# A change to a kernel

A Trainium2 kernel in raw Bass. Each change is traced through the code before it is run; then its result is given, and at the end why.

## The inputs

From the reference program:

~~~python
D_MODEL = 1024
BATCH = 1
SEQ = 256
DEPTH = 2
CHUNK = 64
N_MIXERS = 3
ROPE_THETA = 500000.0
EPS = 1e-6
NEG = -1e30
SWA_HEADS = 16
SWA_KV_HEADS = 2
SWA_HEAD_DIM = 64
SWA_WINDOW = 128
SWA_WINDOW_CHUNKS = SWA_WINDOW // CHUNK
SWA_ROT_DIM = SWA_HEAD_DIM // 4
SWA_QKV_DIM = (SWA_HEADS + 2 * SWA_KV_HEADS) * SWA_HEAD_DIM
SSM_D_INNER = 2 * D_MODEL
SSM_HEAD_DIM = 64
SSM_HEADS = SSM_D_INNER // SSM_HEAD_DIM
SSM_GROUPS = 8
SSM_STATE = 128
SSM_CONV = 4
SSM_BLOCK = CHUNK
SSM_CONV_DIM = SSM_D_INNER + 2 * SSM_GROUPS * SSM_STATE
SSM_IN_DIM = SSM_D_INNER + SSM_CONV_DIM + SSM_HEADS
MLA_HEADS = 16
MLA_Q_RANK = 768
MLA_KV_RANK = 256
MLA_NOPE_DIM = 64
MLA_ROPE_DIM = 32
MLA_V_DIM = 64
MLA_Q_BLOCK = 128
MLA_DOWN_DIM = MLA_Q_RANK + MLA_KV_RANK + MLA_ROPE_DIM
D_FF = 3584
N_EXPERTS = 8
TOP_K = 2
kernel_name = 'hybrid_swa_ssd_mla_moe_trunk'
~~~

The reference program's inputs, by name, type and shape:

~~~text
x: float32 [1, 256, 1024]
positions: int32 [1, 256]
ln_mix: float32 [2, 1024]
ln_ffn: float32 [2, 1024]
ln_final: float32 [1024]
swa_w_qkv: float32 [1, 1024, 1280]
swa_b_qkv: float32 [1, 1280]
swa_sinks: float32 [1, 16]
swa_w_o: float32 [1, 1024, 1024]
ssm_w_in: float32 [1, 1024, 6176]
ssm_conv_w: float32 [1, 4, 4096]
ssm_conv_b: float32 [1, 4096]
ssm_dt_bias: float32 [1, 32]
ssm_a_log: float32 [1, 32]
ssm_d: float32 [1, 32]
ssm_norm: float32 [1, 2048]
ssm_w_out: float32 [1, 2048, 1024]
mla_w_down: float32 [0, 1024, 1056]
mla_q_norm: float32 [0, 768]
mla_kv_norm: float32 [0, 256]
mla_w_uq: float32 [0, 768, 1536]
mla_w_ukv: float32 [0, 256, 2048]
mla_w_o: float32 [0, 1024, 1024]
ffn_w_gu: float32 [1, 1024, 7168]
ffn_w_down: float32 [1, 3584, 1024]
moe_w_router: float32 [1, 1024, 8]
moe_w_gu: float32 [1, 8, 1024, 7168]
moe_w_down: float32 [1, 8, 3584, 1024]
~~~

## The kernel

This version passes the check below. Parts that the changes do not touch are left out, as marked.

~~~python
import math
from contextlib import ExitStack
import numpy as np
import concourse.bass as bass
from concourse import mybir
ALU = mybir.AluOpType
ACT = mybir.ActivationFunctionType
F32 = mybir.dt.float32
F32R = mybir.dt.float32r
I32 = mybir.dt.int32
AXX = mybir.AxisListType.X
AXXY = mybir.AxisListType.XY
P = 128
T = 256
TT = T // P
D = 1024
KD = D // P
EPS = 1e-6
CH = 64
HEADS, KV, HD = 16, 2, 64
PAIRS = HEADS // 2
QKV = (HEADS + 2 * KV) * HD
ROT = HD // 4
NF = ROT // 2
THETA = 500000.0
FF = 3584
KF = FF // P
NJ = FF // 512
WIDE = [2] * (NJ // 2) + [NJ % 2]
FIRST = [8 * j for j in range(len(WIDE))]
ALIGN = 512
DI = 2 * D
KI = DI // P
G, REP, N = 8, 4, 128
SH = G * REP
CONV = 4
CT = (DI + 2 * G * N) // P
E = 8
RING = 6
SPLIT = 3
AHEAD = 3
HI = 6
LEAD = 4
FAR = 4096.0
SLOT = 2048
LAYER_CHUNKS = 6 * NJ
def build(nc, x, positions, ln_mix, ln_ffn, ln_final, swa_w_qkv, swa_b_qkv, swa_sinks, swa_w_o,
          ssm_w_in, ssm_conv_w, ssm_conv_b, ssm_dt_bias, ssm_a_log, ssm_d, ssm_norm, ssm_w_out,
          ffn_w_gu, ffn_w_down, moe_w_router, moe_w_gu, moe_w_down, out):
    ctx = ExitStack()
    def sb(name, shape, dt=F32):
        align = ALIGN if math.prod(shape[1:]) >= ALIGN // 4 else 32
        return ctx.enter_context(nc.sbuf_tensor(name, shape, dt, align_bytes=align))
    def sem(name):
        return ctx.enter_context(nc.semaphore(name))
    with ctx:
        def block_of(w, k0, k, a, n):
            return w.rearrange("(k p) n -> p k n", p=P)[:, k0:k0 + k, a:a + n]
        def halves(w, a, n):
            return [[(block_of(w, k0, 4, a, n), 4, 0, n)] for k0 in (0, 4)]
        B0, C0 = DI + DI, DI + DI + G * N
        stream = []
        for a, n in ((1024, 256), (0, 512), (512, 512)):
            stream += halves(swa_w_qkv[0], a, n)
        for half in range(2):
            for a in (0, 512):
                stream.append(halves(swa_w_o[0], a, 512)[half])
        for j in range(NJ):
            stream += halves(ffn_w_gu[0], j * 512, 512) + halves(ffn_w_gu[0], FF + j * 512, 512)
        for c in range(KF // 2):
            stream.append([(block_of(ffn_w_down[0], 2 * c, 2, 0, D), 2, 0, D)])
        for a in range(0, DI, 512):
            stream += halves(ssm_w_in[0], a, 512)
        for g in range(G):
            for k0 in (0, 4):
                stream.append([(block_of(ssm_w_in[0], k0, 4, DI + 256 * g, 256), 4, 0, 256),
                               (block_of(ssm_w_in[0], k0, 4, B0 + 128 * g, 128), 4, 256, 128),
                               (block_of(ssm_w_in[0], k0, 4, C0 + 128 * g, 128), 4, 384, 128)])
        for c in range(KI // 2):
            stream.append([(block_of(ssm_w_out[0], 2 * c, 2, 0, D), 2, 0, D)])
        QKV0, WO0, FGU0 = 0, 6, 10
        FDN0 = FGU0 + 4 * NJ
        Z0 = FDN0 + KF // 2
        GR0, SO0, MOE0 = Z0 + 8, Z0 + 8 + 2 * G, Z0 + 8 + 2 * G + KI // 2
        assert len(stream) == MOE0 and MOE0 % RING == 0 and LAYER_CHUNKS % RING == 0
        def phase(**shapes):
            with ExitStack() as held:
                return [held.enter_context(nc.sbuf_tensor(name, [P, *s[0]], s[1], align_bytes=ALIGN))[:]
                        for name, s in shapes.items()]
        ring = sb("ring", [P, RING, SLOT])
        w_lo = sb("w_lo", [P, SPLIT, SLOT], F32R)
        _, hT, hT_hi, hT_lo = phase(w_hi_dense=((SPLIT, SLOT), F32R), hT=((KD, T), F32), hT_hi=((KD, T), F32R),
                                    hT_lo=((KD, T), F32R))
        _, decay_mov, decay_stat, after, ident_r = phase(
            w_hi_again=((SPLIT, SLOT), F32R), decay_mov=((TT, REP, P), F32R), decay_stat=((2, 3, P), F32R),
            after=((P,), F32R), ident_r=((P,), F32R))
        w_hi = sb("w_hi", [P, HI, SLOT], F32R)
        slot_loaded = [sem(f"slot_loaded{r}") for r in range(RING)]
        hi_ready = sem("hi_ready")
        lo_ready = sem("lo_ready")
        chunk_used = sem("chunk_used")
        def loads_until(n):
            return sum(16 * len(stream[m]) for m in range(n % RING, n + 1, RING))
        slot_base = [loads_until(MOE0 - RING + r) for r in range(RING)]
        def chunk(n, w, depth=SPLIT):
            return tuple(v[:, n % d, 0:SLOT // w * w].rearrange("p (k n) -> p k n", n=w)
                         for v, d in ((w_hi, depth), (w_lo, SPLIT)))
        h = sb("h", [P, TT, D])
        xs = sb("xs", [P, TT, D])
# ... lines 110 to 142 left out
        xg_rows = nc.dram_tensor("xg_rows", (2 * E + 2, P, D), F32).ap()
        y_rows = nc.dram_tensor("y_rows", (2 * E, P, D), F32).ap()
# ... lines 145 to 155 left out
        S_BANKS = {(0, 0): (1, 2), (0, 1): (3, 0), (1, 0): (4, 5), (1, 1): (6, 7)}
        O_BANK = {(0, 0): 1, (0, 1): 3, (1, 0): 4, (1, 1): 6}
# ... lines 158 to 163 left out
        XC = xs[:].rearrange("p t (a b) -> p (t a b)", b=T).rearrange("p (s a b) -> p s a b", s=2, b=T)
# ... lines 165 to 174 left out
        bank = [ctx.enter_context(nc.psum_tensor(f"bank{i}", [P, 512], F32)) for i in range(8)]
        FIRST_AT = [(2, 0), (2, 1), (3, 0), (3, 1), (4, 0), (4, 1), (5, 0), (6, 0)]
# ... lines 177 to 180 left out
        def of_part(t, q, part):
            return sm[:, t, q].rearrange("p (a x i) -> p x a i", a=2, x=2)[:, part]
        def inv_of(q):
            return st[:, q, 6:8]
        def gu_chunk(c):
            k, n = (2, 1024) if c < 24 else (4, 512)
            gu, q = (c // 4 % 2, c % 4) if c < 24 else (c // 2 % 2, c % 2)
            return k * q, k, gu * FF + c // 8 * 1024, n
        def place_of(head):
            return (head % 2) * PAIRS + head // 2
        x0_loaded, x1_loaded, ident_ready, gains0_loaded, gains0_T = map(
            sem, ("x0_loaded", "x1_loaded", "ident_ready", "gains0_loaded", "gains0_T"))
        gains0_sb, inv_ready = sem("gains0_sb"), sem("inv_ready")
        pos_loaded, vec_loaded, bc_loaded, bias_loaded, dtw_loaded = map(
            sem, ("pos_loaded", "vec_loaded", "bc_loaded", "bias_loaded", "dtw_loaded"))
        const_ready, vec_T, vec_sb = map(sem, ("const_ready", "vec_T", "vec_sb"))
        sq_done, var_done, sqrt_done, xs_done, xT_mm, hT_done, h_done = map(
            sem, ("sq_done", "var_done", "sqrt_done", "xs_done", "xT_mm", "hT_done", "h_done"))
        angle_done, trig_done, qkv_mm, qkv_sb, rope_done, qkT_mm, qkT_sb, s_mm, sm_sub, sm_exp = map(
            sem, ("angle_done", "trig_done", "qkv_mm", "qkv_sb", "rope_done", "qkT_mm", "qkT_sb", "s_mm",
                  "sm_sub", "sm_exp"))
        p_ready, pT_mm, pT_sb, o_mm, o_sb, wo_mm = map(
            sem, ("p_ready", "pT_mm", "pT_sb", "o_mm", "o_sb", "wo_mm"))
        fd_first, hn_done, hn_hi, hn_lo, inv_mm = map(sem, ("fd_first", "hn_done", "hn_hi", "hn_lo", "inv_mm"))
        f_gate, f_up, f_silu, f_h, f_T, f_Tsb = map(
            sem, ("f_gate", "f_up", "f_silu", "f_h", "f_T", "f_Tsb"))
        c_dt, c_nabs, c_e, c_u1, c_ln, c_ea, c_dtA, c_acol, c_z, c_zs = map(
            sem, ("c_dt", "c_nabs", "c_e", "c_u1", "c_ln", "c_ea", "c_dtA", "c_acol", "c_z", "c_zs"))
        c_sums, c_sumsT, c_parts, c_stat, c_abx, c_exp0 = map(
            sem, ("c_sums", "c_sumsT", "c_parts", "c_stat", "c_abx", "c_exp0"))
        c_proj, c_u, c_pad, c_conv, c_xc, c_xT, c_cb, c_abc, c_xd, c_exp, c_m, c_y, c_yadd = map(
            sem, ("c_proj", "c_u", "c_pad", "c_conv", "c_xc", "c_xT", "c_cb", "c_abc", "c_xd",
                  "c_exp", "c_m", "c_y", "c_yadd"))
        c_gated, c_sq, c_var, c_sqrt, c_yT, c_yTsb = map(
            sem, ("c_gated", "c_sq", "c_var", "c_sqrt", "c_yT", "c_yTsb"))
        r_logit, r_max, r_exp, r_sel, r_cnt, r_passes, r_slots = map(
            sem, ("r_logit", "r_max", "r_exp", "r_sel", "r_cnt", "r_passes", "r_slots"))
        rwg_ready, column_ready, so_first, raw_T, r_mm, r_sb, sel_ready, first_mm, first_hi = map(
            sem, ("rwg_ready", "column_ready", "so_first", "raw_T", "r_mm", "r_sb", "sel_ready", "first_mm", "first_hi"))
        last_ready, last_T, last_sb, y_left, y_right, back_mm, h_final, sq_final, y_added = map(
            sem, ("last_ready", "last_T", "last_sb", "y_left", "y_right", "back_mm", "h_final", "sq_final",
                  "y_added"))
        rows_ready, rows_sent, xg_loaded, xg_T, xg_hi, xg_lo = map(
            sem, ("rows_ready", "rows_sent", "xg_loaded", "xg_T", "xg_hi", "xg_lo"))
        m_silu, m_h, m_T, m_This, m_Tsb, m_y, m_ysb, y_stored, y_got_in = map(
            sem, ("m_silu", "m_h", "m_T", "m_This", "m_Tsb", "m_y", "m_ysb", "y_stored", "y_got_in"))
        y_free, zeros_ready, rows_cleared = map(sem, ("y_free", "zeros_ready", "rows_cleared"))
        out_ready, out_stored = map(sem, ("out_ready", "out_stored"))
        ffn_gain_loaded, gain_loaded = map(sem, ("ffn_gain_loaded", "gain_loaded"))
        hT_his, hT_los, o_los, f_This, c_yThi = map(sem, ("hT_his", "hT_los", "o_los", "f_This", "c_yThi"))
        block = ctx.enter_context(nc.Block())
        @block.sync
        def _(sp):
            sp.dma_start(gains0[0:16, :], ln_mix.rearrange("l (k p) -> (l k) p", p=P)).then_inc(gains0_loaded, 16)
            for n, pieces in enumerate(stream):
                if n >= RING:
                    sp.wait_ge(lo_ready, n - RING + 1)
                for src, k, a, w in pieces:
                    width = sum(p[3] for p in pieces)
                    dst = ring[:, n % RING, 0:k * width].rearrange("p (k n) -> p k n", n=width)
                    sp.dma_start(dst[:, :, a:a + w], src).then_inc(slot_loaded[n % RING], 16)
            def experts_chunks(at, e, a, b):
                for c in range(a, b):
                    sp.wait_ge(lo_ready, at * LAYER_CHUNKS + (MOE0 + c - RING + 1))
                    if c < 4 * NJ:
                        k0, k, a, n = gu_chunk(c)
                        src = block_of(moe_w_gu[0, e], k0, k, a, n)
                    else:
                        n = D
                        src = block_of(moe_w_down[0, e], 2 * (c - 4 * NJ), 2, 0, D)
                    dst = ring[:, c % RING, :].rearrange("p (k n) -> p k n", n=n)
                    sp.dma_start(dst, src).then_inc(slot_loaded[c % RING], 16)
            experts_chunks(0, 0, 0, RING)
            sp.wait_ge(r_passes, 1)
            last = sp.value_load(last_i[0:1, 0:1], min_val=E - 1, max_val=2 * E - 1)
            with sp.Fori(0, last, E) as first:
                with sp.Fori(0, E - 1) as e:
                    experts_chunks(first + e, e, RING, LAYER_CHUNKS)
                    experts_chunks(first + e + 1, e + 1, 0, RING)
                experts_chunks(first + (E - 1), E - 1, RING, LAYER_CHUNKS)
                experts_chunks(first + E, 0, 0, RING)
            for t in range(TT):
                sp.wait_ge(out_ready, t + 1)
                sp.dma_start(out[0, t * P:(t + 1) * P], xs[:, t]).then_inc(out_stored, 16)
            sp.wait_ge(out_stored, 16 * TT)
        @block.gpsimd
        def _(pool_e):
            pool_e.memset(ident[:], 0.0)
            pool_e.drain()
            pool_e.affine_select(out=ident[:], in_=ident[:], compare_op=ALU.not_equal, fill=1.0, base=0,
                                 pattern=[[-1, P]], channel_multiplier=1).then_inc(ident_ready, 1)
            pool_e.memset(zeros[:], 0.0).then_inc(zeros_ready, 1)
            pool_e.memset(masked[:], -1e30)
            pool_e.memset(tri[:], 1.0)
            pool_e.memset(tri_lt[:], 1.0)
            pool_e.memset(ones[:], 1.0)
            pool_e.memset(jlt[:], 1.0)
            for i in range(NF):
                pool_e.memset(invf[:, i:i + 1], float(np.float32(THETA ** (-2.0 * i / ROT))))
            pool_e.iota(first_slot[:], [[0, TT], [P, E]], base=0, channel_multiplier=0,
                        allow_small_or_imprecise_dtypes=True)
            pool_e.drain()
            pool_e.affine_select(out=tri[:], in_=tri[:], compare_op=ALU.is_ge, fill=0.0, base=0,
                                 pattern=[[1, P]], channel_multiplier=-1)
            pool_e.affine_select(out=tri_lt[:], in_=tri_lt[:], compare_op=ALU.is_ge, fill=0.0, base=-1,
                                 pattern=[[1, P]], channel_multiplier=-1)
            pool_e.affine_select(out=jlt[:], in_=jlt[:], compare_op=ALU.is_ge, fill=0.0, base=-1,
                                 pattern=[[1, E], [-1, E]], channel_multiplier=0)
            pool_e.drain()
            pool_e.memset(root_table[:], 0.0).then_inc(const_ready, 1)
            pool_e.wait_ge(slot_loaded[1], 16)
            for dst, a in ((bias_kv, 1024), (bias_q0, 0), (bias_q1, 512)):
                pool_e.dma_start(dst, swa_b_qkv[0, a:a + dst.shape[-1]].partition_broadcast(P)).then_inc(bias_loaded, 16)
            for dst, src in ((sinks_in, swa_sinks), (dtb, ssm_dt_bias), (alog, ssm_a_log), (dsk, ssm_d)):
                pool_e.dma_start(dst[:], src[0].partition_broadcast(P)).then_inc(bc_loaded, 16)
            pool_e.dma_start(rw[:], moe_w_router[0].rearrange("(k p) e -> p k e", p=P)).then_inc(bc_loaded, 16)
            pool_e.dma_start(dtw[:], block_of(ssm_w_in[0], 0, KD, C0 + G * N, SH)).then_inc(dtw_loaded, 16)
            pool_e.wait_ge(zeros_ready, 1)
            pool_e.wait_ge(f_gate, 1)
            pool_e.iota(column, [[1, P]], base=-int(FAR), channel_multiplier=0,
                        allow_small_or_imprecise_dtypes=True).then_inc(column_ready, 1)
            for i in range(2 * E + 2):
                for a in range(2):
                    pool_e.dma_start(xg_rows[i][:, 512 * a:512 * (a + 1)], zeros[:]).then_inc(rows_cleared, 16)
            for i in range(E - 1, 2 * E):
                for a in range(2):
                    pool_e.dma_start(y_rows[i][:, 512 * a:512 * (a + 1)], zeros[:]).then_inc(rows_cleared, 16)
            pool_e.wait_ge(rows_cleared, 2 * (3 * E + 3) * 16)
            pool_e.wait_ge(rows_ready, TT)
            pool_e.wait_ge(r_slots, 1)
            for t in range(TT):
                for i in range(2):
                    pool_e.indirect_dma_start(xg_rows.rearrange("i p d -> (i p) d"),
                                              bass.IndirectOffsetOnAxis(slots_i[:, i, t:t + 1], 0),
                                              xs[:, t], None).then_inc(rows_sent, 16)
            pool_e.wait_ge(r_passes, 1)
            last = pool_e.value_load(last_i[0:1, 0:1], min_val=E - 1, max_val=2 * E - 1)
            pool_e.sem_inc(y_free, 1)
            with pool_e.Fori(0, last) as it:
                pool_e.wait_ge(y_stored, it * 16 + 16)
                pool_e.sem_inc(y_free, 1)
            for i in range(2):
                if i == 1:
                    pool_e.wait_ge(y_added, TT)
                for t in range(TT):
                    pool_e.indirect_dma_start(xs[:, t], None, y_rows.rearrange("i p d -> (i p) d"),
                                              bass.IndirectOffsetOnAxis(slots_i[:, i, t:t + 1], 0)
                                              ).then_inc(y_got_in, 16)
        @block.scalar
        def _(act):
            for t, loaded in enumerate((x0_loaded, x1_loaded)):
                act.dma_start(h[:, t], x[0, t * P:(t + 1) * P]).then_inc(loaded, 16)
            for a, src in ((0, ln_ffn), (16, ssm_norm), (32, ssm_conv_b)):
                rows = src.rearrange("l (k p) -> (l k) p", p=P)
                act.dma_start(vecs[a:a + rows.shape[0], :], rows).then_inc(vec_loaded, 16)
            act.dma_start(cwr, ssm_conv_w[0].rearrange("j (k p) -> (j k) p", p=P)).then_inc(vec_loaded, 16)
            for t in range(TT):
                act.dma_start(pos_i[:, t:t + 1], positions[0, t * P:(t + 1) * P].unsqueeze(1)
                              ).then_inc(pos_loaded, 16)
            def load_roots(q):
                act.activation(root_table[:, q:q + 1], ones[:, q:q + 1], ACT.Sqrt)
            def norm(q, ready, counts):
                load_roots(q)
                for t in range(TT):
                    act.wait_ge(ready, counts[t])
                    act.activation(xs[:, t, :], h[:, t, :], ACT.Square,
                                   accum_out=st[:, q, t:t + 1]).then_inc(sq_done, 1)
                act.wait_ge(var_done, q + 1)
                act.activation(st[:, q, 4:6], st[:, q, 2:4], ACT.Sqrt).then_inc(sqrt_done, 1)
            split = [0]
            def ahead(n):
                while split[0] <= min(n, MOE0 - 1):
                    m = split[0]
                    act.wait_ge(slot_loaded[m % RING], loads_until(m))
                    if m >= SPLIT:
                        act.wait_ge(chunk_used, m - SPLIT + 1)
                    w = sum(p[3] * p[1] for p in stream[m])
                    act.activation(w_hi[:, m % SPLIT, 0:w], ring[:, m % RING, 0:w], ACT.Copy).then_inc(hi_ready, 1)
                    split[0] += 1
            def square(q, t):
                act.activation(xs[:, t, :], h[:, t, :], ACT.Square, accum_out=st[:, q, t:t + 1]).then_inc(sq_done, 1)
            def norm_root(q):
                act.wait_ge(var_done, q + 1)
                act.activation(st[:, q, 4:6], st[:, q, 2:4], ACT.Sqrt).then_inc(sqrt_done, 1)
            def norm_hi(q, pieces=range(4)):
                for i in pieces:
                    act.wait_ge(hT_done, 4 * q + i + 1)
                    part = (slice(None), slice((i % 2) * 4, (i % 2) * 4 + 4), slice((i // 2) * P, (i // 2 + 1) * P))
                    act.activation(hT_hi[part], hT[part], ACT.Copy).then_inc(hT_his, 1)
            act.wait_ge(const_ready, 1)
            load_roots(0)
            act.wait_ge(x0_loaded, 16)
            square(0, 0)
            norm_hi(0, (0,))
            ahead(0)
            norm_hi(0, (1,))
            ahead(1)
            act.wait_ge(x1_loaded, 16)
            square(0, 1)
            norm_hi(0, (2, 3))
            ahead(2)
            norm_root(0)
            ahead(4)
            act.wait_ge(angle_done, 1)
            act.activation(trig[:, 3], trig[:, 2], ACT.Sin).then_inc(trig_done, 1)
            act.activation(root_table[:, 7:8], ones[:, 7:8], ACT.Exp)
            ahead(6)
            def heads_T(part):
                if part == 0:
                    act.wait_ge(qkT_mm, 1)
                    act.activation(kT.rearrange("p a (t n) -> p t a n", t=TT),
                                   bank[0][:].rearrange("p (t a n) -> p t a n", t=TT, a=KV), ACT.Copy).then_inc(qkT_sb, 1)
                for t in range(TT):
                    act.wait_ge(qkT_mm, 2 + 2 * part + t)
                    act.activation(qT[:, 4 * part:4 * part + 4, t * P:(t + 1) * P],
                                   bank[6 + t][:].rearrange("p (a b) -> p a b", b=P), ACT.Copy).then_inc(qkT_sb, 1)
            def exponentials(part, t):
                act.wait_ge(sm_sub, 2 * part + t + 1)
                act.activation(of_part(t, 2, part), of_part(t, 2, part), ACT.Exp)
                for p in range(2):
                    for i in range(4):
                        s = p * PAIRS + 4 * part + i
                        ins = act.activation(prob[:, t, s], bank[S_BANKS[part, t][p]][:, i * P:(i + 1) * P], ACT.Exp,
                                             scale=HD ** -0.5, bias=sm[:, t, 1, s:s + 1],
                                             accum_out=sm[:, t, 3, s:s + 1])
                ins.then_inc(sm_exp, 1)
            def weights_T(part, t):
                if part == 1:
                    act.wait_ge(o_mm, t + 1)
                for p in range(2):
                    act.wait_ge(pT_mm, 4 * part + 2 * t + p + 1)
                    s = p * PAIRS + 4 * t
                    act.activation(pT[:, s:s + 4, :], bank[S_BANKS[part, t][p]][:].rearrange("p (a b) -> p a b", b=P),
                                   ACT.Copy).then_inc(pT_sb, 1)
            def heads_out(part, t):
                act.wait_ge(o_mm, 2 * part + t + 1)
                act.activation(oT_hi[:, 4 * part:4 * part + 4, t * P:(t + 1) * P],
                               bank[O_BANK[part, t]][:].rearrange("p (a b) -> p a b", b=P), ACT.Copy).then_inc(o_sb, 1)
# ... lines 419 to 447 left out
            for j in range(NJ + 1):
                for b in range(TT):
                    if j < NJ:
# ... lines 451 to 454 left out
                        act.activation(f_sg[:, b], bank[b][:], ACT.Silu, scale=inv_of(1)[:, b:b + 1]).then_inc(f_silu, 1)
                    else:
                        ahead(FDN0 + 1)
                if j >= 1:
# ... lines 459 to 496 left out
            for s in range(G + 3):
                tiles = (2 * s, 2 * s + 1, KI + s, KI + G + s)
                if s < G:
                    for i in range(2):
# ... lines 501 to 508 left out
                        act.activation(U[:, 2 * i:2 * i + 2, 3:], bank[i][:].rearrange("p (a b) -> p a b", b=T),
                                       ACT.Copy).then_inc(c_u, 1)
                    ahead(GR0 + 2 * s + (3 if s < G - 1 else 4))
                    act.wait_ge(c_conv, s + 1)
                    if s >= 2:
# ... lines 514 to 552 left out
            def ahead_e(at, a, b, depth=HI):
                for c in range(a, b):
                    act.wait_ge(slot_loaded[c % RING], at * (LAYER_CHUNKS // RING * 16)
                                + (slot_base[c % RING] + 16 * (c // RING + 1)))
                    act.wait_ge(chunk_used, at * LAYER_CHUNKS + (MOE0 + c - depth + 1))
                    act.activation(w_hi[:, c % HI], ring[:, c % RING], ACT.Copy).then_inc(hi_ready, 1)
            ahead_e(0, 0, 1, SPLIT)
            load_roots(3)
# ... lines 561 to 579 left out
            act.wait_ge(r_passes, 1)
            last = act.value_load(last_i[0:1, 0:1], min_val=E - 1, max_val=2 * E - 1)
            def rows_split(it):
                for i in range(2):
                    act.wait_ge(xg_T, it * 2 + (i + 1))
                    act.activation(xgT_hi[:, 4 * i:4 * i + 4], bank[i][:].rearrange("p (a b) -> p a b", b=P),
                                   ACT.Copy).then_inc(xg_hi, 1)
            act.sem_inc(m_ysb, 2)
            act.activation(root_table[:, 6:7], ones[:, 6:7], ACT.Silu)
            def expert(it, is_last):
                def m_hi(f):
                    act.wait_ge(m_T, it * NJ + (f + 1))
                    act.activation(m_hT_hi[:, 4 * f:4 * f + 4, :], bank[4 + f % 2][:].rearrange("p (a b) -> p a b", b=P),
                                   ACT.Copy).then_inc(m_This, 1)
                for j, wide in enumerate(WIDE):
                    up = FIRST[j] + 2 * wide
                    ahead_e(it, FIRST[j] + LEAD, up + LEAD)
                    for i in range(wide):
                        act.wait_ge(chunk_used, it * LAYER_CHUNKS + (MOE0 + up))
                        if j >= 1:
                            act.wait_ge(m_h, it * NJ + (2 * j - 2 + i + 1))
                        act.activation(m_sg[:, i], bank[i][:], ACT.Silu).then_inc(m_silu, 1)
                    ahead_e(it, up + LEAD, up + LEAD + 1)
                    if j >= 1:
                        m_hi(2 * j - 2)
                        m_hi(2 * j - 1)
                    if j == 2 and not is_last:
                        act.wait_ge(rows_sent, 16 * 2 * TT)
                        act.dma_start(xg, xg_rows[it + 1]).then_inc(xg_loaded, 16)
                    ahead_e(it, up + LEAD + 1, up + 2 * wide + LEAD)
                c = 4 * NJ + LEAD
                if is_last:
                    act.wait_ge(last_T, 1)
                    act.activation(sel_last_T, bank[0][:, 0:T].rearrange("p (t s) -> p t s", t=TT), ACT.Copy
                                   ).then_inc(last_sb, 1)
                else:
                    rows_split(it)
                ahead_e(it, c, c + 4)
                m_hi(NJ - 1)
                ahead_e(it, c + 4, LAYER_CHUNKS)
                if is_last:
                    load_roots(4)
                    act.wait_ge(m_y, it + 1)
                    act.wait_ge(y_free, it + 1)
                    act.activation(yg[:, 0:512], bank[6][:], ACT.Copy).then_inc(y_left, 1)
                    return
                ahead_e(it + 1, 0, LEAD)
                for i in range(2):
                    act.wait_ge(*((m_y, it + 1), (chunk_used, it * LAYER_CHUNKS + (MOE0 + LAYER_CHUNKS)))[i])
                    if i == 0:
                        act.wait_ge(y_free, it + 1)
                    act.activation(yg[:, 512 * i:512 * (i + 1)], bank[6 + i][:], ACT.Copy).then_inc(m_ysb, 1)
                act.wait_ge(m_ysb, it * 2 + 4)
                act.dma_start(y_rows[it], yg).then_inc(y_stored, 16)
            with act.Fori(0, last) as it:
                expert(it, False)
            act.wait_ge(rows_ready, TT)
            act.dma_start(gain_row, ln_final.partition_broadcast(P)).then_inc(gain_loaded, 16)
            expert(last, True)
            for n in range(2):
                for t in range(TT):
                    act.wait_ge(h_final, 2 * n + t + 1)
                    act.activation(xs[:, t, 512 * n:512 * (n + 1)], h[:, t, 512 * n:512 * (n + 1)], ACT.Square,
                                   accum_out=rt[:, 12, 2 * n + t:2 * n + t + 1]).then_inc(sq_final, 1)
            for r in range(RING):
                act.wait_ge(slot_loaded[r], last * (LAYER_CHUNKS // RING * 16)
                            + (slot_base[r] + LAYER_CHUNKS // RING * 16 + 16))
            act.wait_ge(var_done, 5)
            act.activation(st[:, 4, 4:6], st[:, 4, 2:4], ACT.Sqrt).then_inc(sqrt_done, 1)
        @block.tensor
        def _(pe):
            def product(o, stat, mov, start, stop):
                pe.matmul(o, stat[0], mov[0], start=start, stop=False)
                pe.matmul(o, stat[0], mov[1], start=False, stop=False)
                return pe.matmul(o, stat[1], mov[0], start=False, stop=stop)
            def part(pair, *at):
                return tuple(v[(slice(None), *at)] for v in pair)
            def have(n):
                pe.wait_ge(lo_ready, n + 1)
            hTs = (hT_hi, hT_lo)
            def turn(b, n):
                for i in range(n):
                    pe.matmul(bank[b][:, 0:P], ident[:], ident[:], start=True, stop=True)
            pe.wait_ge(ident_ready, 1)
            turn(1, 6)
            pe.wait_ge(gains0_loaded, 16)
            pe.transpose(bank[0][:, 0:16], gains0[0:16, :], ident[0:16, 0:16]).then_inc(gains0_T, 1)
            def raw_transposes(t):
                for k in range(KD):
                    ins = pe.transpose(bank[4 + 2 * t + k // 4][:, (k % 4) * P:(k % 4 + 1) * P],
                                       h[:, t, k * P:(k + 1) * P], ident[:])
                    if k % 4 == 3:
                        ins.then_inc(xT_mm, 1)
            def norm_T(q):
                for t in range(TT):
                    pe.wait_ge(xs_done, t + 1)
                    for k in range(KD):
                        ins = pe.transpose(bank[4 + 2 * t + k // 4][:, (k % 4) * P:(k % 4 + 1) * P],
                                           xs[:, t, k * P:(k + 1) * P], ident[:])
                        if k % 4 == 3:
                            ins.then_inc(xT_mm, 1)
            def half_product(n, half, t, w, stat, o, start, stop):
                wv = part(chunk(n, w), slice(0, 4))
                for k in range(4):
                    ins = product(o, part(stat, 4 * half + k, slice(t * P, (t + 1) * P)), part(wv, k),
                                  start and k == 0, stop and k == 3)
                return ins
            pe.wait_ge(x0_loaded, 16)
            raw_transposes(0)
            pe.wait_ge(x1_loaded, 16)
            raw_transposes(1)
            pe.wait_ge(gains0_sb, 1)
            turn(1, 6)
            for t in range(TT):
                for half in range(2):
                    pe.wait_ge(hT_los, 2 * t + half + 1)
                    have(QKV0 + half)
                    ins = half_product(QKV0 + half, half, t, 256, hTs, bank[t][:, 0:256], half == 0, half == 1)
                    if t == 1:
                        ins.then_inc(chunk_used, 1)
                if t == 0:
                    ins.then_inc(qkv_mm, 1)
            pe.wait_ge(vec_loaded, 4 * 16)
            pe.wait_ge(const_ready, 1)
            pe.transpose(bank[7][:, 0:64], vecs[0:64, :], ident[0:64, 0:64])
            pe.transpose(bank[7][:, P:2 * P], cwr[:], ident[:]).then_inc(vec_T, 1)
            for half in range(2):
                have(QKV0 + 2 + half)
                for t in range(TT):
                    ins = half_product(QKV0 + 2 + half, half, t, 512, hTs, bank[2 + t][:], half == 0, half == 1)
                    if t == 1 or half == 1:
                        ins.then_inc((qkv_mm, chunk_used)[t], 1)
            have(QKV0 + 4)
            half_product(QKV0 + 4, 0, 0, 512, hTs, bank[4][:], True, False)
            half_product(QKV0 + 4, 0, 1, 512, hTs, bank[5][:], True, False).then_inc(chunk_used, 1)
            def heads_T(part):
                pe.wait_ge(rope_done, part + 1)
                if part == 0:
# ... lines 718 to 721 left out
                    ins.then_inc(qkT_mm, 1)
                else:
                    pe.wait_ge(qkT_sb, 3)
                for t in range(TT):
# ... lines 726 to 731 left out
            def scores(part, t):
                pe.wait_ge(qkT_sb, 3 * part + 2 + t if part == 0 else 5)
                for p in range(2):
                    o = bank[S_BANKS[part, t][p]]
# ... lines 736 to 750 left out
            def weights_T(part, t):
                for p in range(2):
                    pe.wait_ge(p_ready, 4 * part + 2 * t + p + 1)
                    for i in range(4):
                        ins = pe.transpose(bank[S_BANKS[part, t][p]][:, i * P:(i + 1) * P],
                                           prob[:, t, p * PAIRS + 4 * part + i], ident[:])
                    ins.then_inc(pT_mm, 1)
            def values(part, t):
                pe.wait_ge(pT_sb, 4 * part + 2 * t + 2)
                for p in range(2):
                    for i in range(4):
                        kv = (2 * (4 * part + i) + p) // (HEADS // KV)
                        for c in (2 * t, 2 * t + 1):
                            v = (vmid[:, kv * HD:(kv + 1) * HD] if c == 2 else
                                 qkv[:, t, (HEADS + KV + kv) * HD:(HEADS + KV + kv + 1) * HD])
                            ins = pe.matmul(bank[O_BANK[part, t]][p * HD:(p + 1) * HD, i * P + (c % 2) * CH:
# ... lines 767 to 771 left out
            def wo(half, n, t):
                have(WO0 + 2 * half + n)
                pe.wait_ge(o_los, 2 * half + t + 1)
                return half_product(WO0 + 2 * half + n, half, t, 512, oTs, bank[2 * t + n][:], half == 0, half == 1)
# ... lines 776 to 802 left out
            def times_1024(n, stat, outs, done):
                for half in range(2):
                    have(n + half)
                    for t in range(TT):
                        ins = half_product(n + half, half, t, 512, stat, outs[t], half == 0, half == 1)
                        if t == 1 or half == 1:
                            ins.then_inc((done, chunk_used)[t], 1)
            def first_1024(n, stat, outs, done, at, between):
                for t in range(TT):
                    for half in range(2):
                        have(n + half)
                        pe.wait_ge(hT_los, at + 2 * t + half + 1)
                        ins = half_product(n + half, half, t, 512, stat, outs[t], half == 0, half == 1)
                        if t == 1:
                            ins.then_inc(chunk_used, 1)
                        if (t, half) == (0, 0):
                            between()
                    if t == 0:
                        ins.then_inc(done, 1)
            def second_tile():
                pe.wait_ge(h_done, 4)
                raw_transposes(1)
            first_1024(FGU0, hTs, [bank[0][:], bank[1][:]], f_gate, 4, second_tile)
            def f_transposes(j):
                for b in range(TT):
                    pe.wait_ge(f_h, 2 * j + b + 1)
                    if j >= 1:
                        pe.wait_ge(f_Tsb, 2 * (j - 1) + b + 1)
                    for a in range(4):
                        ins = pe.transpose(bank[4 + b][:, a * P:(a + 1) * P], f_hh[:, b, a * P:(a + 1) * P],
                                           ident[:])
                    ins.then_inc(f_T, 1)
# ... lines 835 to 867 left out
            def second_tile():
                pe.wait_ge(h_done, 8)
                raw_transposes(1)
# ... lines 871 to 899 left out
            def y_transposes(g):
                pe.wait_ge(c_gated, g + 1)
                if g >= 1:
                    pe.wait_ge(c_yTsb, 2 * g)
                for k in range(2):
                    for t in range(TT):
                        ins = pe.transpose(bank[7][:, k * T + t * P:k * T + (t + 1) * P],
                                           y[:, g, t, k * P:(k + 1) * P], ident[:])
                ins.then_inc(c_yT, 1)
            def out_product(c, tiles=range(TT)):
                pe.wait_ge(c_yTsb, 2 * c + 2)
                return times_rows(SO0, (yT_hi, yT_lo), c, KI, tiles)
            def cross_decay(g):
                pe.wait_ge(c_exp0, 2 * g + 1)
                pe.matmul(bank[4][:], decay_stat[:, g % 2, 2], decay_mov[:, 1], start=True, stop=True).then_inc(c_abx, 1)
            for s in range(G + 2):
# ... lines 916 to 956 left out
                if 0 <= g < G:
                    if g >= 1:
                        pe.wait_ge(c_exp, g)
                    else:
                        pe.wait_ge(c_zs, 8)
                    pe.wait_ge(c_stat, g + 1)
# ... lines 963 to 975 left out
                    B_, C_ = XC[:, g % 2, 2], XC[:, g % 2, 3]
# ... lines 977 to 1028 left out
            pe.wait_ge(r_passes, 1)
            last = pe.value_load(last_i[0:1, 0:1], min_val=E - 1, max_val=2 * E - 1)
            def rows_transposed(it):
                pe.wait_ge(xg_loaded, it * 16 + 16)
                for k in range(KD):
                    ins = pe.transpose(bank[k // 4][:, (k % 4) * P:(k % 4 + 1) * P], xg[:, k * P:(k + 1) * P], ident[:])
                    if k % 4 == 3:
                        ins.then_inc(xg_T, 1)
            def expert(it, is_last):
                def have_e(c):
                    pe.wait_ge(lo_ready, it * LAYER_CHUNKS + (MOE0 + c + 1))
                def m_transposes(f):
                    pe.wait_ge(m_h, it * NJ + (f + 1))
                    if f >= 2:
                        pe.wait_ge(m_Tsb, it * NJ + (f - 1))
                    for a in range(4):
                        ins = pe.transpose(bank[4 + f % 2][:, a * P:(a + 1) * P], m_hh[:, f % 2, a * P:(a + 1) * P],
                                           ident[:])
                    ins.then_inc(m_T, 1)
                pe.wait_ge(xg_lo, it * 2 + 2)
                for j, wide in enumerate(WIDE):
                    chunks, k_tiles = 2 * wide, 4 // wide
                    for gu in range(2):
                        if j >= 1:
                            pe.wait_ge((m_silu, m_h)[gu], it * NJ + 2 * j)
                        for q in range(chunks):
                            c = FIRST[j] + gu * chunks + q
                            have_e(c)
                            wv = chunk(c, 512 * wide, HI)
                            for i in range(wide):
                                for k in range(k_tiles):
                                    ins = product(bank[2 * gu + i][:], part((xgT_hi, xgT_lo), k_tiles * q + k),
                                                  part(wv, k, slice(512 * i, 512 * (i + 1))), q == 0 and k == 0,
                                                  q == chunks - 1 and k == k_tiles - 1)
                            ins.then_inc(chunk_used, 1)
                        if gu == 0 and j >= 1:
                            m_transposes(2 * j - 2)
                            m_transposes(2 * j - 1)
                pe.wait_ge(m_silu, it * NJ + NJ)
                if is_last:
                    pe.wait_ge(last_ready, 1)
                    for t in range(TT):
                        ins = pe.transpose(bank[0][:, t * P:(t + 1) * P], sel_last[:, t], ident[:])
                    ins.then_inc(last_T, 1)
                else:
                    rows_transposed(it)
                pe.wait_ge(m_ysb, it * 2 + 2)
                for c in range(2 * NJ):
                    if c == 4:
                        m_transposes(NJ - 1)
                    have_e(4 * NJ + c)
                    wv = chunk(4 * NJ + c, D, HI)
                    pe.wait_ge(m_Tsb, it * NJ + (c // 2 + 1))
                    for k in range(2):
                        for i in range(2):
                            ins = product(bank[6 + i][:], part((m_hT_hi, m_hT_lo), 2 * c + k),
                                          part(wv, k, slice(512 * i, 512 * (i + 1))), c == 0 and k == 0,
                                          c == 2 * NJ - 1 and k == 1)
                            if c == 2 * NJ - 1 and k == 1 and i == 0:
                                ins.then_inc(m_y, 1)
                    ins.then_inc(chunk_used, 1)
            with pe.Fori(0, last) as it:
                expert(it, False)
            expert(last, True)
            pe.wait_ge(last_sb, 1)
            for n in range(2):
# ... lines 1095 to 1099 left out
        def _(dve):
            def variance(n, src, var):
                dve.tensor_scalar(src[:, 2:4], src[:, 0:2], 1.0 / n, EPS, ALU.mult, ALU.add).then_inc(var, 1)
            def root(q, n, src, var, rooted, v_inc, rooted_at):
                variance(n, src, var)
                return inverse(src, rooted, rooted_at)
# ... lines 1106 to 1137 left out
            def norm_lo(q, i):
                dve.wait_ge(hT_his, 4 * q + i + 1)
                part = (slice(None), slice((i % 2) * 4, (i % 2) * 4 + 4), slice((i // 2) * P, (i // 2 + 1) * P))
                dve.tensor_tensor(hT_lo[part], hT[part], hT_hi[part].bitcast(F32), ALU.subtract).then_inc(hT_los, 1)
            split = [0]
            def ahead(n):
                while split[0] <= min(n, MOE0 - 1):
                    m = split[0]
                    dve.wait_ge(hi_ready, m + 1)
                    w = sum(p[3] * p[1] for p in stream[m])
                    dve.tensor_tensor(w_lo[:, m % SPLIT, 0:w], ring[:, m % RING, 0:w],
                                      w_hi[:, m % SPLIT, 0:w].bitcast(F32), ALU.subtract).then_inc(lo_ready, 1)
                    split[0] += 1
            def piece(i):
                return (slice(None), slice((i % 2) * 4, (i % 2) * 4 + 4), slice((i // 2) * P, (i // 2 + 1) * P))
            def raw_gain(q, i, gain_at):
                dve.wait_ge(xT_mm, 4 * q + i + 1)
                k = gain_at + 4 * (i % 2)
                dve.tensor_tensor(hT[piece(i)], bank[4 + i][:].rearrange("p (a b) -> p a b", b=P),
                                  vT[:, k:k + 4].unsqueeze(2).to_broadcast([P, 4, P]), ALU.mult).then_inc(hT_done, 1)
# ... lines 1158 to 1175 left out
            def biased(t, a, w, o, bias):
                dve.scalar_tensor_tensor(qkv[:, t, a:a + w], o, inv[:, t:t + 1], bias, ALU.mult, ALU.add)
# ... lines 1178 to 1200 left out
            for bits in (5, 13, 21, 60):
                part = float(np.float32(left)) if bits == 60 else math.floor(left * 2.0 ** bits) / 2.0 ** bits
                left -= part
                dve.scalar_tensor_tensor(trig[:, 2], trig[:, 1], -part, src, ALU.mult, ALU.add)
# ... lines 1205 to 1246 left out
            def largest(part, t):
                for p in range(2):
                    dve.wait_ge(s_mm, 4 * part + 2 * t + p + 1)
                    s = p * PAIRS + 4 * part
                    dve.tensor_reduce(sm[:, t, 0, s:s + 4],
                                      bank[S_BANKS[part, t][p]][:].rearrange("p (a b) -> p a b", b=P), AXX, ALU.max)
                less = sinks[:].rearrange("p (a x i) -> p x a i", a=2, x=2)[:, part]
                dve.drain()
                dve.scalar_tensor_tensor(of_part(t, 1, part), of_part(t, 0, part), -scale, less, ALU.mult, ALU.min)
                dve.drain()
                dve.tensor_tensor(of_part(t, 2, part), of_part(t, 1, part), less, ALU.subtract).then_inc(sm_sub, 1)
            def normed(part, t):
                dve.wait_ge(sm_exp, 2 * part + t + 1)
                dve.tensor_tensor(of_part(t, 3, part), of_part(t, 3, part), of_part(t, 2, part), ALU.add)
                dve.drain()
                dve.reciprocal(of_part(t, 3, part), of_part(t, 3, part))
                dve.drain()
                for p in range(2):
                    s = p * PAIRS + 4 * part
                    dve.tensor_tensor(prob[:, t, s:s + 4], prob[:, t, s:s + 4],
                                      sm[:, t, 3, s:s + 4].unsqueeze(2).to_broadcast([P, 4, P]),
                                      ALU.mult).then_inc(p_ready, 1)
            def out_lo(part, t):
                dve.wait_ge(o_sb, 2 * part + t + 1)
                at = (slice(None), slice(4 * part, 4 * part + 4), slice(t * P, (t + 1) * P))
                dve.tensor_tensor(oT_lo[at], bank[O_BANK[part, t]][:].rearrange("p (a b) -> p a b", b=P),
                                  oT_hi[at].bitcast(F32), ALU.subtract).then_inc(o_los, 1)
# ... lines 1274 to 1295 left out
            def residual(t, n, ready):
                dve.wait_ge(*ready)
                hh = h[:, t, 512 * n:512 * (n + 1)]
                dve.tensor_tensor(hh, hh, bank[2 * t + n][:], ALU.add).then_inc(h_done, 1)
# ... lines 1300 to 1325 left out
            def f_lo(j):
                for b in range(TT):
                    dve.wait_ge(f_This, 2 * j + b + 1)
                    part = (slice(None), slice(4 * j, 4 * j + 4), slice(b * P, (b + 1) * P))
                    dve.tensor_tensor(f_hT_lo[part], bank[4 + b][:].rearrange("p (a b) -> p a b", b=P),
                                      f_hT_hi[part].bitcast(F32), ALU.subtract).then_inc(f_Tsb, 1)
# ... lines 1332 to 1441 left out
            for s in range(G + 3):
                if s < G:
# ... lines 1444 to 1450 left out
                    ins.then_inc(c_conv, 1)
                    ahead(GR0 + 2 * s + (3 if s < G - 1 else 4))
                if s >= G:
                    ahead(SO0 + 2 * (s - G + 1))
# ... lines 1455 to 1500 left out
            def ahead_e(at, a, b):
                for c in range(a, b):
                    dve.wait_ge(hi_ready, at * LAYER_CHUNKS + (MOE0 + c + 1))
                    dve.wait_ge(chunk_used, at * LAYER_CHUNKS + (MOE0 + c - SPLIT + 1))
                    dve.tensor_tensor(w_lo[:, c % SPLIT], ring[:, c % RING], w_hi[:, c % HI].bitcast(F32),
                                      ALU.subtract).then_inc(lo_ready, 1)
            ahead_e(0, 0, 1)
            for t in range(TT):
# ... lines 1509 to 1580 left out
            dve.wait_ge(r_passes, 1)
            last = dve.value_load(last_i[0:1, 0:1], min_val=E - 1, max_val=2 * E - 1)
            def shares():
                dve.wait_ge(r_exp, 1)
# ... lines 1585 to 1593 left out
                dve.tensor_scalar(rt[:, 9, 2:3], rt[:, 9, 1:2], float(P), (E - 1) * P + FAR, ALU.mult, ALU.add)
                dve.drain()
                dve.tensor_tensor(gates[:], gates[:], rt[:, 8, 0:TT].unsqueeze(1).to_broadcast([P, 2, TT]), ALU.mult)
                dve.tensor_scalar(rt[:, 14, 0:TT], r3[6][:, :, E - 1], rt[:, 9, 2:3], None, ALU.subtract)
                dve.drain()
                for t in range(TT):
                    ins = dve.tensor_scalar(sel_last[:, t], column, rt[:, 14, t:t + 1], rt[:, 13, t:t + 1],
                                            ALU.is_equal, ALU.mult)
                ins.then_inc(last_ready, 1)
            def rows_added(i, t):
                dve.wait_ge(y_got_in, 16 * TT * (i + 1))
                dve.scalar_tensor_tensor(h[:, t], xs[:, t], gates[:, i, t:t + 1], h[:, t], ALU.mult,
                                         ALU.add).then_inc(y_added, 1)
            def rows_split(it):
                for i in range(2):
                    dve.wait_ge(xg_hi, it * 2 + (i + 1))
                    dve.tensor_tensor(xgT_lo[:, 4 * i:4 * i + 4], bank[i][:].rearrange("p (a b) -> p a b", b=P),
                                      xgT_hi[:, 4 * i:4 * i + 4].bitcast(F32), ALU.subtract).then_inc(xg_lo, 1)
            def expert(it, is_last):
                def m_lo(f):
                    dve.wait_ge(m_This, it * NJ + (f + 1))
                    dve.tensor_tensor(m_hT_lo[:, 4 * f:4 * f + 4, :],
                                      bank[4 + f % 2][:].rearrange("p (a b) -> p a b", b=P),
                                      m_hT_hi[:, 4 * f:4 * f + 4, :].bitcast(F32), ALU.subtract).then_inc(m_Tsb, 1)
                def hidden(j):
                    for i in range(WIDE[j]):
                        f = 2 * j + i
                        dve.wait_ge(chunk_used, it * LAYER_CHUNKS + (MOE0 + FIRST[j] + 4 * WIDE[j]))
                        dve.wait_ge(m_silu, it * NJ + (f + 1))
                        if f >= 2:
                            dve.wait_ge(m_T, it * NJ + (f - 1))
                        dve.tensor_tensor(m_hh[:, i], m_sg[:, i], bank[2 + i][:], ALU.mult).then_inc(m_h, 1)
                for j, wide in enumerate(WIDE):
                    up = FIRST[j] + 2 * wide
                    if j >= 1:
                        hidden(j - 1)
                    ahead_e(it, FIRST[j] + 3, up + 3)
                    if j >= 1:
                        m_lo(2 * j - 2)
                        m_lo(2 * j - 1)
                    if is_last and j == 0:
                        shares()
                    if is_last and j == 2:
                        rows_added(0, 0)
                    ahead_e(it, up + 3, up + wide + 3)
                    if is_last and j == 2:
                        rows_added(0, 1)
                    ahead_e(it, up + wide + 3, up + 2 * wide + 3)
                c = 4 * NJ + 3
                hidden(len(WIDE) - 1)
                if not is_last:
                    rows_split(it)
                ahead_e(it, c, c + 4)
                m_lo(NJ - 1)
                ahead_e(it, c + 4, c + 6)
                if is_last:
                    rows_added(1, 0)
                ahead_e(it, c + 6, c + 8)
                if is_last:
                    rows_added(1, 1)
                ahead_e(it, c + 8, LAYER_CHUNKS)
                if not is_last:
                    ahead_e(it + 1, 0, AHEAD)
            with dve.Fori(0, last) as it:
                expert(it, False)
            expert(last, True)
            dve.wait_ge(chunk_used, last * LAYER_CHUNKS + (MOE0 + LAYER_CHUNKS))
            dve.tensor_copy(yg[:, 512:1024], bank[7][:]).then_inc(y_right, 1)
            for n in range(2):
                for t in range(TT):
                    dve.wait_ge(back_mm, 2 * n + t + 1)
                    hh = h[:, t, 512 * n:512 * (n + 1)]
                    dve.tensor_tensor(hh, hh, bank[2 * n + t][:], ALU.add).then_inc(h_final, 1)
            dve.wait_ge(sq_final, 4)
            dve.tensor_tensor(st[:, 4, 0:2], rt[:, 12, 0:2], rt[:, 12, 2:4], ALU.add)
            dve.drain()
            i = root(4, D, st[:, 4], var_done, sqrt_done, 1, 5)
            dve.wait_ge(gain_loaded, 16)
            for t in range(TT):
                dve.scalar_tensor_tensor(xs[:, t], h[:, t], i[:, t:t + 1], gain_row, ALU.mult,
                                         ALU.mult).then_inc(out_ready, 1)
_INS = ["x", "positions", "ln_mix", "ln_ffn", "ln_final", "swa_w_qkv", "swa_b_qkv", "swa_sinks", "swa_w_o",
        "ssm_w_in", "ssm_conv_w", "ssm_conv_b", "ssm_dt_bias", "ssm_a_log", "ssm_d", "ssm_norm", "ssm_w_out",
        "ffn_w_gu", "ffn_w_down", "moe_w_router", "moe_w_gu", "moe_w_down"]
def kernel(**inputs):
    import concourse.bacc as bacc
    from concourse.bass_utils import run_bass_kernel_spmd
    nc = bacc.Bacc("TRN2", target_bir_lowering=False, num_devices=1)
    arrays, args = {}, {}
    for name in _INS:
        a = np.ascontiguousarray(inputs[name])
        arrays[name + "_in"] = a
        args[name] = nc.dram_tensor(name + "_in", a.shape, mybir.dt.from_np(a.dtype), kind="ExternalInput").ap()
    args["out"] = nc.dram_tensor("out", (1, T, D), F32, kind="ExternalOutput").ap()
    build(nc, **args)
    got = run_bass_kernel_spmd(nc, [arrays], core_ids=[0])
    return got.results[0]["out"]
~~~

## The check

Each version is built for the chip and then run in the instruction-level simulator with its race detector on. The run must end, and the outputs must be finite and agree with the reference within bounds. A version can fail by a data race, a semaphore race, a deadlock, NaN or inf, wrong values, a read of memory that it has not written, or a refusal by the build. The simulator fills memory that was never written with NaN and refuses most reads of bytes that still belong to an earlier tile.

## Change 1, to the kernel above

~~~diff
--- before.py
+++ after.py
@@ -40,6 +40,7 @@
 SPLIT = 3
 AHEAD = 3
 HI = 6
+FIRST_LOADS = RING + 2
 LEAD = 4
 FAR = 4096.0
 SLOT = 2048
@@ -250,15 +251,15 @@
                         src = block_of(moe_w_down[0, e], 2 * (c - 4 * NJ), 2, 0, D)
                     dst = ring[:, c % RING, :].rearrange("p (k n) -> p k n", n=n)
                     sp.dma_start(dst, src).then_inc(slot_loaded[c % RING], 16)
-            experts_chunks(0, 0, 0, RING)
+            experts_chunks(0, 0, 0, FIRST_LOADS)
             sp.wait_ge(r_passes, 1)
             last = sp.value_load(last_i[0:1, 0:1], min_val=E - 1, max_val=2 * E - 1)
             with sp.Fori(0, last, E) as first:
                 with sp.Fori(0, E - 1) as e:
-                    experts_chunks(first + e, e, RING, LAYER_CHUNKS)
-                    experts_chunks(first + e + 1, e + 1, 0, RING)
-                experts_chunks(first + (E - 1), E - 1, RING, LAYER_CHUNKS)
-                experts_chunks(first + E, 0, 0, RING)
+                    experts_chunks(first + e, e, FIRST_LOADS, LAYER_CHUNKS)
+                    experts_chunks(first + e + 1, e + 1, 0, FIRST_LOADS)
+                experts_chunks(first + (E - 1), E - 1, FIRST_LOADS, LAYER_CHUNKS)
+                experts_chunks(first + E, 0, 0, FIRST_LOADS)
             for t in range(TT):
                 sp.wait_ge(out_ready, t + 1)
                 sp.dma_start(out[0, t * P:(t + 1) * P], xs[:, t]).then_inc(out_stored, 16)
@@ -326,6 +327,9 @@
                     pool_e.indirect_dma_start(xs[:, t], None, y_rows.rearrange("i p d -> (i p) d"),
                                               bass.IndirectOffsetOnAxis(slots_i[:, i, t:t + 1], 0)
                                               ).then_inc(y_got_in, 16)
+            pool_e.wait_ge(slot_loaded[RING - 1], last * (LAYER_CHUNKS // RING * 16)
+                           + (slot_base[RING - 1] + LAYER_CHUNKS // RING * 16 + 16))
+            pool_e.sem_inc(lo_ready, FIRST_LOADS - RING)
         @block.scalar
         def _(act):
             for t, loaded in enumerate((x0_loaded, x1_loaded)):
@@ -643,7 +647,7 @@
                                    accum_out=rt[:, 12, 2 * n + t:2 * n + t + 1]).then_inc(sq_final, 1)
             for r in range(RING):
                 act.wait_ge(slot_loaded[r], last * (LAYER_CHUNKS // RING * 16)
-                            + (slot_base[r] + LAYER_CHUNKS // RING * 16 + 16))
+                            + (slot_base[r] + LAYER_CHUNKS // RING * 16 + (32 if r < FIRST_LOADS - RING else 16)))
             act.wait_ge(var_done, 5)
             act.activation(st[:, 4, 4:6], st[:, 4, 2:4], ACT.Sqrt).then_inc(sqrt_done, 1)
         @block.tensor
~~~

### Trace

1. The diff, hunk by hunk.
 - Constants: `FIRST_LOADS = RING + 2`, which is 8.
 - sync: the expert loads are cut at 8 instead of 6. This touches `ring`, `slot_loaded[0..5]` and waits on `lo_ready`.
 - gpsimd, at its end: a wait on `slot_loaded[5]`, then `sem_inc(lo_ready, 2)`.
 - scalar, near its end: the waits on `slot_loaded[0]` and `slot_loaded[1]` ask for 32 instead of 16 above the base.

2. Constants. NJ = 7, so LAYER_CHUNKS = 42 and LAYER_CHUNKS // RING = 7. A pass adds 7*16 = 112 to each `slot_loaded`. The Fori on sync steps by E, so the passes it serves are a multiple of 8. The other engines run `last` + 1 passes, so `last` is 7 or 15 in a run that ends. Its computation is left out.

3. First trip on sync: `experts_chunks(0, 0, 0, 8)`. Each chunk waits `lo_ready >= MOE0 + c - 5`. Chunks 0..5 need MOE0-5..MOE0, as before. Chunk 6 needs MOE0+1 and chunk 7 needs MOE0+2, and both now come before `r_passes`. Can that block? The vector engine's `ahead_e(0, 0, 1)` gives MOE0+1. Its expert starts at chunk 3, so chunks 1 and 2 must be split in the left-out lines before it. Those need `hi_ready`, loaded slots and stream progress in `chunk_used`, and nothing sync issues after `r_passes`. Sync merely reaches its value load a little later; no cycle is seen.

4. Middle trips. At e = 0, first = 0: chunks 8..41 of pass 0, then chunks 0..7 of pass 1 with expert index 1. Next trip: 8..41 of pass 1. The concatenated order of loads, their `at`, weights, slots and thresholds equals the old one; only the cut moved. With last = 15, `experts_chunks(8, 0, 0, 8)` is followed by `experts_chunks(8, 0, 8, 42)` in the second outer trip. Nothing is skipped or doubled. In steady state chunk 6 overwrites slot 0 after `lo_ready` has counted chunk 0, whose subtraction waited on `hi_ready`, whose copy waited on `slot_loaded[0]`. Both the old write and its reads are therefore finished.

5. Last trip, last = 7: `experts_chunks(8, 0, 0, 8)`. The vector engine's total of `lo_ready` is MOE0 + 8*42 = MOE0 + 336. Chunk 0 waits for MOE0+331 and chunk 5 for MOE0+336, all reachable. Chunk 6 waits for MOE0+337 and chunk 7 for MOE0+338, which no split will ever supply. The gpsimd hunk adds exactly 2, giving MOE0+338. The count closes.

6. Can gpsimd reach its increment? It waits `slot_loaded[5] >= 7*112 + slot_base[5] + 112 + 16`, the completion of final chunk 5. That load needs all vector splits, which need `rows_added(1, ...)`, whose gathers gpsimd has already issued. Sync then goes on, scalar sees 32 on slots 0 and 1, and the square root and the outputs follow. The new expression uses `last`, already loaded on gpsimd, in a register-valued wait like the `it * 16 + 16` one. No deadlock.

7. Is `lo_ready` now ambiguous, with two engines incrementing it? The gpsimd increment follows completion of final chunk 5, whose issue waited for MOE0+336, so every vector increment precedes it. Tensor waits ask for at most MOE0+336, which the vector engine alone supplies; a late tensor wait meets a value already sufficient. The two sync waits above 336 can be met only by gpsimd. Thresholds stay unambiguous.

8. Scalar totals: slots 0 and 1 receive final chunks 0, 6 and 1, 7, hence 32; slots 2..5 receive one each, hence 16. No waiter asks for the intermediate 16 of slot 0, so the shared counter misleads no one.

9. Memory of the two extra loads. Final chunk 6 writes `ring[:, 0]` and chunk 7 writes `ring[:, 1]`. Readers: the last pass's reads were counted by MOE0+336, so they are done. Earlier writers: final chunk 0 wrote `ring[:, 0]` in full, all 2048 columns (k = 2, n = 1024), and chunk 1 wrote `ring[:, 1]`. What makes chunk 6 wait for chunk 0's DMA? In step 4 the closing chain went through scalar's wait on `slot_loaded[0]`. Here no split follows. Sync's wait is met by gpsimd, and gpsimd waited on `slot_loaded[RING - 1]` only. Scalar's wait on `slot_loaded[0]` comes at its end, asks for chunk 6 as well, and releases nothing to sync before chunk 6.

10. Does completion of chunk 5 imply completion of chunk 0? Both are issued on sync's queue. The Trainium skill's page on DMA bandwidth and descriptors says DMAs on one queue are not ordered by it, completion is not FIFO per issuing engine, and the ordering an author has is the DMA's own completion semaphore. The same page says a semaphore write lands after earlier writes of its own SDMA engine. With 128 partitions on both sides all 16 engines take part in each load, so on silicon chunk 0 has probably landed. That is a property of the split over engines, not an order the semaphores express: no wait between the two writes names `slot_loaded[0]` or `slot_loaded[1]`. A detector that orders DMAs by completion semaphores sees two unordered writes to the same bytes of slot 0, then of slot 1.

11. Values: nobody reads these last loads, so outputs cannot change. No new buffer or PSUM access exists, and space is unchanged.

12. Weighing. Counts, deadlock and semaphore thresholds close. What remains is the write-after-write on ring slots 0 and 1 in the closing loads, present on every schedule because the ordering wait is missing, whatever the timing. The forecast is a data race between the DMA of final chunk 0 and that of chunk 6. The doubt is whether the detector credits order within one queue.

Verdict before the run: it fails with a data race (chance of passing: 27 in 100).

### Result

The version passed the check.

## Why change 1 passed

A near version failed with a semaphore race:

~~~text
SemaphoreRace: DVE (I-8747) increments semaphore 107:lo_ready from 420 to 421 and is not ordered after SP (I-792)'s wait for it >= 418, which can be met by DVE (I-8731) (incremented it to 418) and also by this update: on hardware the wait may pass after either.
~~~

From that version to this one:

~~~diff
--- before.py
+++ after.py
@@ -328,4 +328,7 @@
                                               bass.IndirectOffsetOnAxis(slots_i[:, i, t:t + 1], 0)
                                               ).then_inc(y_got_in, 16)
+            pool_e.wait_ge(slot_loaded[RING - 1], last * (LAYER_CHUNKS // RING * 16)
+                           + (slot_base[RING - 1] + LAYER_CHUNKS // RING * 16 + 16))
+            pool_e.sem_inc(lo_ready, FIRST_LOADS - RING)
         @block.scalar
         def _(act):
@@ -1659,8 +1662,4 @@
                 expert(it, False)
             expert(last, True)
-            for r in range(FIRST_LOADS - RING):
-                dve.wait_ge(slot_loaded[r], last * (LAYER_CHUNKS // RING * 16)
-                            + (slot_base[r] + LAYER_CHUNKS // RING * 16 + 16))
-                dve.sem_inc(lo_ready, 1)
             dve.wait_ge(chunk_used, last * LAYER_CHUNKS + (MOE0 + LAYER_CHUNKS))
             dve.tensor_copy(yg[:, 512:1024], bank[7][:]).then_inc(y_right, 1)
~~~

The weakest place is the extra `lo_ready` increment. MOE0 is 84, so the vector splits end at 420, while sync's closing waits ask for 415 to 422. Two counts must come from elsewhere, and must not land while splits are still pending.

In the near version, `dve.sem_inc(lo_ready, 1)` followed only a wait on final chunk 0, whose load needs 415. The last split's `chunk_used` wait asks for 417, so the tensor engine had seen `lo_ready` at 417. Nothing showed that 418, 419 and 420 had landed, or that sync's waits for them had passed. The Trainium skill's PSUM page says the sequencer waits for dispatch of earlier engine instructions, not their completion. The extra count could therefore stand in for a split. The message names exactly that: the increment 420 to 421 against SP's wait for 418, the first value not covered.

Here `pool_e.wait_ge(slot_loaded[RING - 1], ...)` demands final chunk 5. Sync issues that load only after `lo_ready` reaches 420, so all splits have landed and sync's waits through 420 have passed. `sem_inc(lo_ready, FIRST_LOADS - RING)` then gives 422, which only the waits for 421 and 422 need.

The same wait covers the rewrite of ring slots 0 and 1, by the strongly ordered semaphore write described in the DMA page.

On a chip. No chip run of this version is shown, and a pass in the simulator leaves that open.

The trace in hindsight. Steps 9 and 10 went wrong. Step 10 stated the deciding rule, that a semaphore write "lands after earlier writes of its own SDMA engine", then set it aside and assumed that only a wait naming `slot_loaded[0]` could order chunk 0 before chunk 6.

The code has 128 partitions outermost on both sides, `"(k p) n -> p k n"` and `ring[:, c % RING, :]`, so by the DMA page each load uses k = 16. The full increment of chunk 5 then means that every engine's earlier share of chunks 0 and 1 has landed. The warning about completion order concerns a later load with smaller k, which is absent here.

Step 12's "present on every schedule" falls with this. The run reported no such race; that alone does not show which ordering the detector credits. Step 7 was right about `lo_ready`, and steps 5 and 6 recount correctly.

To carry over. When a second engine supplies the last counts of a semaphore, check, for each wait that these counts could help to meet, that they are ordered after that wait or after the increments it counted; a `sem_inc` does not follow even its own engine's pending work. For two loads of one slot on one queue, look for a wait on the full increment of a load between them that reaches the issuer before the second, and work out k, before calling them unordered.
